# A change to a kernel

A Trainium2 kernel in Tile for eight cores. Each change is traced through the code before it is run; then its result is given, and at the end why.

## The inputs

From the reference program:

~~~python
D_MODEL = 1024
BATCH = 1
SEQ = 2048
DEPTH = 1
HEAD_DIM = 64
FOX_HEADS = 8
FOX_WIDTH = FOX_HEADS * HEAD_DIM
DIFF_HEADS = 4
DIFF_V_DIM = 2 * HEAD_DIM
DIFF_WIDTH = DIFF_HEADS * DIFF_V_DIM
DIFF_QK_WIDTH = DIFF_HEADS * 2 * HEAD_DIM
MIX_WIDTH = FOX_WIDTH + DIFF_WIDTH
D_FF = 4 * D_MODEL
Q_BLOCK = 128
RMS_EPS = 1e-6
FORGET_BIAS_INIT = 3.0
LAMBDA_INIT_STD = 0.1
IN_SPLITS = (FOX_WIDTH, FOX_WIDTH, FOX_WIDTH, FOX_HEADS, DIFF_QK_WIDTH, DIFF_QK_WIDTH, DIFF_WIDTH)
IN_COLS = sum(IN_SPLITS)
kernel_name = "hybrid_fox_diffattn_block"
_drawn_inputs = setup_float32
def setup_float32(seed: int = 0) -> dict:
    key = jax.random.key(0)
    ks = jax.random.split(key, 16)
    f32 = jnp.float32
    def gain(k, n):
        return 1.0 + 0.02 * jax.random.normal(k, (DEPTH, n), f32)
    return {
        "x": jax.random.normal(ks[0], (BATCH, SEQ, D_MODEL), f32),
        "g_pre_mix": gain(ks[1], D_MODEL),
        "w_in": jax.random.normal(ks[2], (DEPTH, D_MODEL, IN_COLS), f32) * D_MODEL ** -0.5,
        "b_forget": FORGET_BIAS_INIT + 0.1 * jax.random.normal(ks[3], (DEPTH, FOX_HEADS), f32),
        "lambda_q1": LAMBDA_INIT_STD * jax.random.normal(ks[4], (DEPTH, HEAD_DIM), f32),
        "lambda_k1": LAMBDA_INIT_STD * jax.random.normal(ks[5], (DEPTH, HEAD_DIM), f32),
        "lambda_q2": LAMBDA_INIT_STD * jax.random.normal(ks[6], (DEPTH, HEAD_DIM), f32),
        "lambda_k2": LAMBDA_INIT_STD * jax.random.normal(ks[7], (DEPTH, HEAD_DIM), f32),
        "g_subln": gain(ks[8], DIFF_V_DIM),
        "w_out": jax.random.normal(ks[9], (DEPTH, MIX_WIDTH, D_MODEL), f32) * MIX_WIDTH ** -0.5,
        "g_post_mix": gain(ks[10], D_MODEL),
        "g_pre_mlp": gain(ks[11], D_MODEL),
        "w_up": jax.random.normal(ks[12], (DEPTH, D_MODEL, D_FF), f32) * D_MODEL ** -0.5,
        "w_down": jax.random.normal(ks[13], (DEPTH, D_FF, D_MODEL), f32) * D_FF ** -0.5,
        "g_post_mlp": gain(ks[14], D_MODEL),
    }
def setup_float32(seed=0):
    import zlib
    import numpy as np
    out = dict(_drawn_inputs(seed))
    spreads = {}
    factors = {'b_forget': 23.312,
     'g_subln': 3.849,
     'g_post_mix': 10.567,
     'g_pre_mlp': 37.481,
     'g_post_mlp': 60.904}
    for name, (base, spread) in spreads.items():
        noise = np.random.default_rng([zlib.crc32(name.encode()), seed]).standard_normal(out[name].shape)
        drawn = base * np.exp(spread * noise) if base else spread * noise
        out[name] = __import__('jax').numpy.asarray(drawn.astype(out[name].dtype))
    for name, factor in factors.items():
        out[name] = (out[name] * factor).astype(out[name].dtype)
    return out
def setup_inputs():
    return {k: jnp.asarray(v).astype(jnp.bfloat16) for k, v in setup_float32(0).items()}
~~~

## The kernel

This version passes the check below. Lines that stand in the diff are not repeated here, as marked.

~~~python
from contextlib import ExitStack
import ml_dtypes
# ... lines 3 to 11 stand in the diff
AX = mybir.AxisListType
F32 = mybir.dt.float32
BF = mybir.dt.bfloat16
GROUPS = [list(range(8))]
P = 128
S = 2048
D = 1024
KD = 8
CH = 512
NCH = 4
NT = 16
FF = 4096
# ... lines 24 to 30 stand in the diff
    nc = tc.nc
    out = outs[0]
    x = ins["x"]
    w_in, w_out, w_up, w_down = ins["w_in"], ins["w_out"], ins["w_up"], ins["w_down"]
    slopes = 4.0 ** -(np.arange(8) // 2 + 1.0)
    pos = np.arange(S)
    t_ident = nc.inline_tensor(np.eye(P, dtype=np.float32), name="c_ident")
# ... lines 38 to 44 stand in the diff
    t_tri = nc.inline_tensor(np.triu(np.ones((NT, NT)), 1).astype(np.float32), name="c_tri")
# ... lines 46 to 57 stand in the diff
        qF = qkp.tile([P, S], BF, name="qF")
        kF = qkp.tile([P, S], BF, name="kF")
        qD = qkp.tile([P, S], BF, name="qD")
        kD = qkp.tile([P, S], BF, name="kD")
        V = pp.tile([P, NT, 194], BF, name="V")
        ident = pp.tile([P, P], F32, name="ident")
        identb = pp.tile([P, P], BF, name="identb")
        mask = pp.tile([P, P], BF, name="mask")
        onesb = pp.tile([P, P], BF, name="onesb")
        tri = pp.tile([NT, NT], F32, name="tri")
        kbias = pp.tile([P, NT], F32, name="kbias")
        negc = pp.tile([P, NT], F32, name="negc")
# ... lines 70 to 75 stand in the diff
        gsub = pp.tile([P, 1], BF, name="gsub")
        lamv = pp.tile([P, 4, 64], BF, name="lamv")
        neglam = pp.tile([P, 1], F32, name="neglam")
        gpost = pp.tile([P, D], BF, name="gpost")
# ... lines 80 to 116 stand in the diff
            nc.sync.dma_start(out=lamv[:, i, :], in_=ins[nme][0:1, :].to_broadcast([P, 64]))
        nc.sync.dma_start(out=gpost[:], in_=ins["g_post_mix"][0:1, :].to_broadcast([P, D]))
        nc.sync.dma_start(out=gpm[:], in_=ins["g_post_mlp"][0:1, :].to_broadcast([P, D]))
        for c in range(2):
            nc.sync.dma_start(out=w_ot[:, c * 4:(c + 1) * 4, :],
                              in_=w_out[0, c * 512:(c + 1) * 512, :].rearrange("(c p) n -> p c n", p=P))
# ... lines 123 to 154 stand in the diff
                                     start=i == 0, stop=i == 1)
            R = rp.tile([P, CH], F32, name="R")
            nc.scalar.activation(out=R[:], in_=rps[:], func=ACT.Ln, scale=1.0 / D, bias=epst[:])
            nc.scalar.activation(out=R[:], in_=R[:], func=ACT.Exp, scale=-0.5)
            rl = rstd[:, j * 4:(j + 1) * 4]
# ... lines 160 to 172 stand in the diff
                for c in range(KD):
                    nc.tensor.matmul(vps[:, i, 0:193], lhsT=xT[j][:, c, o:o + P], rhs=wv[:, c, :], start=c == 0, stop=c == KD - 1)
            for i in range(2):
                t = 2 * t2 + i
# ... lines 177 to 219 stand in the diff
            nc.vector.tensor_scalar(out=w_ot[:, c, :], in0=w_ot[:, c, :], scalar1=gs8[:], scalar2=None, op0=ALU.mult)
        lpr = wk.tile([P, 2, 64], F32, name="lpr", tag="C")
        lsum = sm.tile([P, 2], F32, name="lsum")
        nc.vector.tensor_mul(lpr[:, 0, :], lamv[:, 0, :], lamv[:, 1, :])
        nc.vector.tensor_mul(lpr[:, 1, :], lamv[:, 2, :], lamv[:, 3, :])
# ... lines 225 to 246 stand in the diff
                if kb >= 4 * j:
# ... lines 248 to 254 stand in the diff
                        o = acc[:, qb, :]
                        vv = V[:, kb, 129:194]
# ... lines 257 to 291 stand in the diff
                                           op0=ALU.mult, op1=ALU.add)
            osq = wk.tile([P, 4, 128], F32, name="osq", tag="C")
            nc.vector.tensor_mul(osq[:], o[:], o[:])
            ss4 = sm.tile([P, 4], F32, name="ss4")
            nc.vector.tensor_reduce(out=ss4[:], in_=osq[:], axis=AX.X, op=ALU.add)
            r4 = rstd_of(ss4[:], 128, 4)
            mixr = wk.tile([P, D], BF, name="mixr", tag="A", bufs=2)
# ... lines 299 to 362 stand in the diff
~~~

## The check

Each version is built for the chip and then run in the instruction-level simulator with its race detector on. The run must end, and the outputs must be finite and agree with the reference within bounds. A version can fail by a data race, a semaphore race, a deadlock, NaN or inf, wrong values, a read of memory that it has not written, or a refusal by the build. The simulator fills memory that was never written with NaN and refuses most reads of bytes that still belong to an earlier tile. Tile gives a tile its slot at its first write; tiles of one tag take their slots in the order in which the code first writes them, while other ready work may be reordered; a deadlock over slots is found when the kernel is built.

## Change 1, to the kernel above

~~~diff
--- before.py
+++ after.py
@@ -3,9 +3,11 @@
 import numpy as np
 import concourse.bass as bass
 from concourse import mybir
-from concourse.kernels.custom_comms.mesh import (
-    tile_mesh_allgather_device,
-    tile_mesh_alltoall_device,
+from concourse.kernels.custom_comms.mesh import tile_mesh_alltoall_device
+from concourse.libnrt import (
+    PhysicalAddress,
+    get_dma_mask_from_physical,
+    logical_to_physical_core_id,
 )
 ACT = mybir.ActivationFunctionType
 ALU = mybir.AluOpType
@@ -24,7 +26,7 @@
 NF = 32
 EPS = 1e-6
 LAM_INIT = 0.2
-W_EARLY = 8
+AUG = 67
 def input_shard_spec():
     return {}
 def kernel(tc, ins, outs):
@@ -38,7 +40,7 @@
     t_identb = nc.inline_tensor(np.eye(P).astype(ml_dtypes.bfloat16), name="c_identb")
     keep = np.where(np.arange(P)[None, :] >= np.arange(P)[:, None], 3.0e38, 0.0)
     t_mask = nc.inline_tensor(keep.astype(ml_dtypes.bfloat16), name="c_mask")
-    qrow = np.stack([-8.0 * np.outer(slopes, pos // P * P), -8.0 * np.outer(slopes, pos % P)], 1)
+    qrow = np.stack([-8.0 * np.outer(slopes, pos // P * P), -8.0 * np.outer(slopes, pos % P), np.zeros((8, S))], 1)
     t_qrow = nc.inline_tensor(qrow.astype(ml_dtypes.bfloat16), name="c_qrow")
     kb = slopes[:, None, None] * (np.arange(P)[None, :, None] + P * np.arange(NT)[None, None, :])
     t_kbias = nc.inline_tensor(kb.astype(np.float32), name="c_kbias")
@@ -46,12 +48,14 @@
     with ExitStack() as st:
         pp = st.enter_context(tc.sbuf_pool(name="pp", bufs=1))
         dr = st.enter_context(tc.tile_pool(name="dr", bufs=1, space=bass.MemoryType.DRAM))
-        pid_s = nc.sync.partition_id()
-        pid_a = nc.scalar.partition_id()
-        pid_g = nc.gpsimd.partition_id()
+        psS = st.enter_context(tc.psum_pool(name="psS", bufs=2))
+        ps1 = st.enter_context(tc.psum_pool(name="ps1", bufs=1))
+        def bank(tag, shape, dt=F32):
+            if tag == "sc":
+                return psS.tile(shape, dt, name="sc", tag="sc")
+            return ps1.tile(shape, dt, name=tag, tag=tag)
         nc.scalar.preload_act_table_set("natural_log_exp_and_others")
         w_upt = pp.tile([P, KD, FF], BF, name="w_upt")
-        w_dn1 = pp.tile([P, W_EARLY, D], BF, name="w_dn1")
         w_ot = pp.tile([P, KD, D], BF, name="w_ot")
         qkx = ExitStack()
         qkp = qkx.enter_context(tc.sbuf_pool(name="qkp", bufs=1, side="right"))
@@ -70,6 +74,7 @@
         rstd = pp.tile([P, NT], F32, name="rstd")
         fl = pp.tile([P, NT], F32, name="fl")
         epst = pp.tile([P, 1], F32, name="epst")
+        mhalf = pp.tile([P, 4], F32, name="mhalf")
         bft = pp.tile([P, 1], BF, name="bft")
         gpre = pp.tile([P, KD], BF, name="gpre")
         gmlp = pp.tile([P, KD], BF, name="gmlp")
@@ -80,37 +85,46 @@
         gpm = pp.tile([P, D], BF, name="gpm")
         sendA = pp.tile([P, 8, 192], BF, name="send")
         recvA = pp.tile([P, 8, 192], BF, name="recv")
+        wk = st.enter_context(tc.sbuf_pool(name="wk", bufs=1, reuse_waits="tile"))
+        ppool = st.enter_context(tc.sbuf_pool(name="ppool", bufs=4, reuse_waits="tile"))
+        sm = st.enter_context(tc.sbuf_pool(name="sm", bufs=3, reuse_waits="tile"))
         early = ExitStack()
         ep = early.enter_context(tc.sbuf_pool(name="ep", bufs=1))
+        rp = early.enter_context(tc.sbuf_pool(name="rp", bufs=2))
         wqk = ep.tile([P, KD, 256], BF, name="wqk")
         wv = ep.tile([P, KD, 193], BF, name="wv")
         xT = [ep.tile([P, KD, CH], BF, name=f"xT{j}") for j in range(NCH)]
         def wcol(c0, step, n, pid):
             return w_in[0, :, bass.ds(pid * step + c0, n)].rearrange("(c p) n -> p c n", p=P)
-        nc.scalar.dma_start(out=wqk[:, :, 0:64], in_=wcol(0, 64, 64, pid_a))
-        nc.scalar.dma_start(out=wqk[:, :, 64:128], in_=wcol(1544, 64, 64, pid_a))
-        nc.scalar.dma_start(out=wqk[:, :, 128:192], in_=wcol(512, 64, 64, pid_a))
-        nc.scalar.dma_start(out=wqk[:, :, 192:256], in_=wcol(2056, 64, 64, pid_a))
-        for j in range(NCH):
+        def load_xt(j):
             nc.sync.dma_start_transpose(out=xT[j][:], in_=x[0, j * CH:(j + 1) * CH, :])
-        nc.gpsimd.dma_start(out=gpre[:], in_=ins["g_pre_mix"][0].rearrange("(c p) -> p c", p=P))
-        nc.gpsimd.dma_start(out=wv[:, :, 0:128],
-                            in_=w_in[0, :, bass.ds((pid_g // 2) * 128 + 2568, 128)].rearrange("(c p) n -> p c n", p=P))
-        nc.gpsimd.dma_start(out=wv[:, :, 128:192], in_=wcol(1024, 64, 64, pid_g))
-        nc.gpsimd.dma_start(out=wv[:, :, 192:193], in_=wcol(1536, 1, 1, pid_g))
-        nc.gpsimd.dma_start(out=ident[:], in_=t_ident[:, :])
-        nc.gpsimd.dma_start(out=identb[:], in_=t_identb[:, :])
-        nc.gpsimd.dma_start(out=mask[:], in_=t_mask[:, :])
-        nc.gpsimd.dma_start(out=tri[:], in_=t_tri[:, :])
-        nc.gpsimd.dma_start(out=kbias[:], in_=t_kbias[bass.ds(pid_g, 1), :, :].rearrange("o p t -> (o p) t"))
-        nc.gpsimd.dma_start(out=qD[64:66, :], in_=t_qrow[bass.ds(pid_g, 1), :, :].rearrange("o p t -> (o p) t"))
-        nc.gpsimd.dma_start(out=bft[:], in_=ins["b_forget"][:, bass.ds(pid_g, 1)].to_broadcast([P, 1]))
         nc.gpsimd.memset(onesb[:], 1.0)
+        load_xt(0)
+        pid_s = nc.sync.partition_id()
+        pid_a = nc.scalar.partition_id()
+        nc.scalar.dma_start(out=gpre[:], in_=ins["g_pre_mix"][0].rearrange("(c p) -> p c", p=P))
+        for w0, c0 in ((0, 0), (64, 1544), (128, 512), (192, 2056)):
+            nc.sync.dma_start(out=wqk[:, :, w0:w0 + 64], in_=wcol(c0, 64, 64, pid_s))
+        load_xt(1)
+        load_xt(2)
+        nc.sync.dma_start(out=wv[:, :, 0:128],
+                          in_=w_in[0, :, bass.ds((pid_s // 2) * 128 + 2568, 128)].rearrange("(c p) n -> p c n", p=P))
+        nc.sync.dma_start(out=wv[:, :, 128:192], in_=wcol(1024, 64, 64, pid_s))
+        load_xt(3)
+        nc.sync.dma_start(out=wv[:, :, 192:193], in_=wcol(1536, 1, 1, pid_s))
+        nc.scalar.dma_start(out=kbias[:], in_=t_kbias[bass.ds(pid_a, 1), :, :].rearrange("o p t -> (o p) t"))
+        nc.scalar.dma_start(out=qD[64:AUG, :], in_=t_qrow[bass.ds(pid_a, 1), :, :].rearrange("o p t -> (o p) t"))
+        nc.scalar.dma_start(out=bft[:], in_=ins["b_forget"][:, bass.ds(pid_a, 1)].to_broadcast([P, 1]))
+        nc.scalar.dma_start(out=mask[:], in_=t_mask[:, :])
+        nc.scalar.dma_start(out=ident[:], in_=t_ident[:, :])
+        nc.scalar.dma_start(out=tri[:], in_=t_tri[:, :])
         nc.gpsimd.memset(epst[:], EPS)
-        nc.gpsimd.memset(kF[64:66, :], 1.0)
-        nc.gpsimd.memset(kD[64:66, :], 1.0)
+        nc.gpsimd.memset(mhalf[:], -0.5)
+        nc.gpsimd.memset(kD[64:AUG, :], 1.0)
+        nc.gpsimd.memset(kF[64:AUG, :], 1.0)
         nc.gpsimd.memset(V[:, :, 0:1], 1.0)
         nc.gpsimd.memset(V[:, :, 193:194], 1.0)
+        nc.sync.dma_start(out=identb[:], in_=t_identb[:, :])
         nc.sync.dma_start(out=gsub[:], in_=ins["g_subln"][0].rearrange("(p o) -> p o", o=1))
         nc.sync.dma_start(out=gmlp[:], in_=ins["g_pre_mlp"][0].rearrange("(c p) -> p c", p=P))
         for i, nme in enumerate(("lambda_q1", "lambda_k1", "lambda_q2", "lambda_k2")):
@@ -123,32 +137,25 @@
         for q in range(4):
             nc.sync.dma_start(out=w_upt[:, :, q * 1024:(q + 1) * 1024],
                               in_=w_up[0, :, q * 1024:(q + 1) * 1024].rearrange("(c p) n -> p c n", p=P))
-        for q in range(W_EARLY // 4):
-            nc.sync.dma_start(out=w_dn1[:, q * 4:(q + 1) * 4, :],
-                              in_=w_down[0, q * 512:(q + 1) * 512, :].rearrange("(c p) n -> p c n", p=P))
-        ips = ExitStack()
-        psq = ips.enter_context(tc.psum_pool(name="psq", bufs=3))
-        psr = ips.enter_context(tc.psum_pool(name="psr", bufs=1))
-        psv = ips.enter_context(tc.psum_pool(name="psv", bufs=2))
-        pss = ips.enter_context(tc.psum_pool(name="pss", bufs=1))
-        sqp = ips.enter_context(tc.sbuf_pool(name="sqp", bufs=1))
-        rp = ips.enter_context(tc.sbuf_pool(name="rp", bufs=2))
-        for c in range(KD):
-            nc.vector.tensor_scalar(out=wqk[:, c, :], in0=wqk[:, c, :], scalar1=gpre[:, c:c + 1], scalar2=None, op0=ALU.mult)
-        for c in range(KD):
-            nc.vector.tensor_scalar(out=wv[:, c, :], in0=wv[:, c, :], scalar1=gpre[:, c:c + 1], scalar2=None, op0=ALU.mult)
+        warm = bank("d0", [P, P])
+        for i in range(56):
+            nc.tensor.matmul(warm[:], lhsT=onesb[:], rhs=onesb[:], start=True, stop=True, skip_group_check=True)
+        def fold_gain(w):
+            for c in range(KD):
+                nc.vector.tensor_scalar(out=w[:, c, :], in0=w[:, c, :], scalar1=gpre[:, c:c + 1], scalar2=None, op0=ALU.mult)
+        fold_gain(wqk)
         for j in range(NCH):
             cs = slice(j * CH, (j + 1) * CH)
-            sq = sqp.tile([P, KD, CH], BF, name="sq")
+            sq = ep.tile([P, KD, CH], BF, name="sq")
             nc.scalar.activation(out=sq[:, 0:4, :], in_=xT[j][:, 0:4, :], func=ACT.Square)
             nc.vector.tensor_mul(sq[:, 4:8, :], xT[j][:, 4:8, :], xT[j][:, 4:8, :])
             nc.vector.tensor_add(sq[:, 0:4, :], sq[:, 0:4, :], sq[:, 4:8, :])
             sq2 = rp.tile([P, 2, CH], BF, name="sq2")
             nc.vector.tensor_add(sq2[:], sq[:, 0:2, :], sq[:, 2:4, :])
-            rps = psr.tile([P, CH], F32, name="rps")
+            rps = bank("u", [P, CH])
             for i in range(2):
                 nc.tensor.matmul(rps[:], lhsT=onesb[:], rhs=sq2[:, i, :], start=i == 0, stop=i == 1)
-            rlp = pss.tile([P, 4], F32, name="rlp")
+            rlp = bank("f", [P, 4])
             for t in range(4):
                 for i in range(2):
                     nc.tensor.matmul(rlp[:, t:t + 1], lhsT=sq2[:, i, t * P:(t + 1) * P], rhs=onesb[:, 0:1],
@@ -160,13 +167,14 @@
             nc.scalar.activation(out=rl, in_=rlp[:], func=ACT.Ln, scale=1.0 / D, bias=epst[:])
             nc.scalar.activation(out=rl, in_=rl, func=ACT.Exp, scale=-0.5)
             for (w0, tf, td) in ((0, qF, qD), (128, kF, kD)):
-                ps = psq.tile([P, CH], F32, name="qkps")
+                ps = bank("sc", [P, CH])
                 for c in range(KD):
                     nc.tensor.matmul(ps[:], lhsT=wqk[:, c, w0:w0 + 128], rhs=xT[j][:, c, :], start=c == 0, stop=c == KD - 1)
                 nc.vector.tensor_mul(tf[0:64, cs], ps[0:64, :], R[0:64, :])
                 nc.vector.tensor_mul(td[0:64, cs], ps[64:128, :], R[64:128, :])
+        fold_gain(wv)
         for t2 in range(NT // 2):
-            vps = psv.tile([P, 2, 256], F32, name="vps")
+            vps = bank(f"y{t2 % 2}", [P, 2, 256])
             for i in range(2):
                 t = 2 * t2 + i
                 j, o = t // 4, (t % 4) * P
@@ -177,43 +185,41 @@
                 nc.vector.tensor_scalar(out=V[:, t, 1:193], in0=vps[:, i, 0:192], scalar1=rstd[:, t:t + 1], scalar2=None, op0=ALU.mult)
             nc.vector.tensor_tensor(out=fl[:, 2 * t2:2 * t2 + 2].unsqueeze(2), in0=vps[:, :, 192:193],
                                     in1=rstd[:, 2 * t2:2 * t2 + 2].unsqueeze(2), op=ALU.mult)
-        f2 = rp.tile([P, NT], F32, name="f2")
+        f2 = sm.tile([P, NT], F32, name="f2")
         nc.vector.tensor_scalar(out=fl[:], in0=fl[:], scalar1=bft[:], scalar2=None, op0=ALU.add)
         nc.scalar.activation(out=f2[:], in_=fl[:], func=ACT.Abs)
         nc.scalar.activation(out=f2[:], in_=f2[:], func=ACT.Exp, scale=-1.0)
         nc.scalar.activation(out=f2[:], in_=f2[:], func=ACT.Ln, bias=1.0)
         nc.vector.scalar_tensor_tensor(out=fl[:], in0=fl[:], scalar=0.0, in1=f2[:], op0=ALU.min, op1=ALU.subtract)
-        ctp = pss.tile([NT, P], F32, name="rlp")
+        ctp = bank("f", [NT, P])
         nc.tensor.transpose(ctp[:], fl[:], ident[:])
-        lfT = rp.tile([NT, P], F32, name="lfT")
-        one16 = rp.tile([NT, P], F32, name="one16")
-        cT = rp.tile([NT, P], F32, name="cT")
-        hl = rp.tile([NT, 2, P], BF, name="hl")
+        lfT = wk.tile([NT, P], F32, name="lfT", tag="xr")
+        one16 = wk.tile([NT, P], F32, name="one16", tag="C")
+        cT = wk.tile([NT, P], F32, name="cT", tag="B")
+        cR = wk.tile([NT, P], F32, name="cR", tag="A", bufs=2)
+        hl = wk.tile([NT, 3, P], BF, name="hl", tag="A", bufs=2)
         nc.gpsimd.memset(one16[:], 1.0)
         nc.vector.tensor_copy(lfT[:], ctp[:])
         nc.vector.tensor_tensor_scan(out=cT[:], data0=one16[:], data1=lfT[:], initial=0.0, op0=ALU.mult, op1=ALU.add)
-        pfp = pss.tile([NT, 1], F32, name="rlp")
+        pfp = bank("f", [NT, 1])
         nc.tensor.matmul(pfp[:], lhsT=tri[:], rhs=cT[:, P - 1:P], start=True, stop=True)
         nc.vector.tensor_scalar(out=cT[:], in0=cT[:], scalar1=pfp[:], scalar2=None, op0=ALU.add)
         nc.vector.tensor_scalar(out=hl[:, 0, :], in0=cT[:], scalar1=8.0, scalar2=None, op0=ALU.mult)
-        nc.vector.scalar_tensor_tensor(out=hl[:, 1, :], in0=cT[:], scalar=8.0, in1=hl[:, 0, :], op0=ALU.mult, op1=ALU.subtract)
-        cdr = dr.tile([2, S], BF, name="cdr")
-        nc.sync.dma_start(out=cdr[:, :].rearrange("h (t q) -> t h q", q=P), in_=hl[:])
-        nc.sync.dma_start(out=qF[64:66, :], in_=cdr[:, :])
-        cnp = pss.tile([P, NT], F32, name="rlp")
+        nc.vector.scalar_tensor_tensor(out=cR[:], in0=cT[:], scalar=8.0, in1=hl[:, 0, :], op0=ALU.mult, op1=ALU.subtract)
+        nc.vector.tensor_copy(hl[:, 1, :], cR[:])
+        nc.vector.tensor_tensor(out=hl[:, 2, :], in0=cR[:], in1=hl[:, 1, :], op=ALU.subtract)
+        cdr = dr.tile([3, S], BF, name="cdr")
+        nc.scalar.dma_start(out=cdr[:, :].rearrange("h (t q) -> t h q", q=P), in_=hl[:])
+        nc.scalar.dma_start(out=qF[64:AUG, :], in_=cdr[:, :])
+        cnp = bank("f", [P, NT])
         nc.tensor.transpose(cnp[:], cT[:], ident[0:NT, 0:NT])
         nc.vector.tensor_scalar(out=negc[:], in0=cnp[:], scalar1=-1.0, scalar2=None, op0=ALU.mult)
-        ips.close()
         early.close()
         lp = st.enter_context(tc.sbuf_pool(name="lp", bufs=1, reuse_waits="tile"))
-        wk = st.enter_context(tc.sbuf_pool(name="wk", bufs=1, reuse_waits="tile"))
-        ppool = st.enter_context(tc.sbuf_pool(name="ppool", bufs=4, reuse_waits="tile"))
-        sm = st.enter_context(tc.sbuf_pool(name="sm", bufs=3, reuse_waits="tile"))
-        w_dn2 = lp.tile([P, NF - W_EARLY, D], BF, name="w_dn2")
-        for q in range((NF - W_EARLY) // 4):
-            r0 = (W_EARLY + q * 4) * P
-            nc.sync.dma_start(out=w_dn2[:, q * 4:(q + 1) * 4, :],
-                              in_=w_down[0, r0:r0 + 512, :].rearrange("(c p) n -> p c n", p=P))
+        w_dn = lp.tile([P, NF, D], BF, name="w_dn")
+        for q in range(NF // 4):
+            nc.sync.dma_start(out=w_dn[:, q * 4:(q + 1) * 4, :],
+                              in_=w_down[0, q * 512:(q + 1) * 512, :].rearrange("(c p) n -> p c n", p=P))
         gs8 = sm.tile([P, 1], F32, name="gs8")
         nc.vector.tensor_scalar(out=gs8[:], in0=gsub[:], scalar1=1.0 - LAM_INIT, scalar2=None, op0=ALU.mult)
         for c in range(4, 8):
@@ -225,22 +231,17 @@
         nc.vector.tensor_reduce(out=lsum[:], in_=lpr[:], axis=AX.X, op=ALU.add)
         nc.scalar.activation(out=lsum[:], in_=lsum[:], func=ACT.Exp)
         nc.vector.tensor_scalar(out=neglam[:], in0=lsum[:, 1:2], scalar1=lsum[:, 0:1], scalar2=-LAM_INIT, op0=ALU.subtract, op1=ALU.add)
-        psS = st.enter_context(tc.psum_pool(name="psS", bufs=2))
-        psF = st.enter_context(tc.psum_pool(name="psF", bufs=1))
-        psD = st.enter_context(tc.psum_pool(name="psD", bufs=1))
-        psU = st.enter_context(tc.psum_pool(name="psU", bufs=1))
-        psY = st.enter_context(tc.psum_pool(name="psY", bufs=1))
         def attention(j, diff, send):
             qT, kT, bias = (qD, kD, kbias) if diff else (qF, kF, negc)
             if diff:
-                acc = psD.tile([P, 2, 512], F32, name="accD")
+                acc = [bank("d0", [P, 2, 129]), bank("d1", [P, 2, 129])]
             else:
-                acc = psF.tile([P, 4, 65], F32, name="accF")
+                acc = bank("f", [P, 4, 65])
             for kb in range(4 * j + 4):
                 d = max(0, kb - 4 * j)
                 q0 = d * P
-                sc = psS.tile([P, CH], F32, name="sc")
-                nc.tensor.matmul(sc[:, q0:], lhsT=kT[0:66, kb * P:(kb + 1) * P], rhs=qT[0:66, j * CH + q0:(j + 1) * CH],
+                sc = bank("sc", [P, CH])
+                nc.tensor.matmul(sc[:, q0:], lhsT=kT[0:AUG, kb * P:(kb + 1) * P], rhs=qT[0:AUG, j * CH + q0:(j + 1) * CH],
                                  start=True, stop=True)
                 pt = ppool.tile([P, CH], BF, name="pt")
                 nc.scalar.activation(out=pt[:, q0:], in_=sc[:, q0:], func=ACT.Exp, scale=0.125, bias=bias[:, kb:kb + 1])
@@ -248,7 +249,7 @@
                     nc.vector.tensor_tensor(out=pt[:, q0:q0 + P], in0=pt[:, q0:q0 + P], in1=mask[:], op=ALU.min)
                 for qb in range(d, 4):
                     if diff:
-                        o = acc[:, qb // 2, (qb % 2) * 129:(qb % 2) * 129 + 129]
+                        o = acc[qb // 2][:, qb % 2, :]
                         vv = V[:, kb, 0:129]
                         first = kb == 0 and qb % 2 == 0
                     else:
@@ -257,35 +258,36 @@
                         first = kb == 0 and qb == 0
                     nc.tensor.matmul(o, lhsT=pt[:, qb * P:(qb + 1) * P], rhs=vv, start=first, stop=kb == 4 * j + qb,
                                      skip_group_check=True)
-            rec = sm.tile([P, 4], F32, name="rec")
             b0 = (j % 2) * 4
             if diff:
-                a = acc[:, :, 0:258].rearrange("p a (b c) -> p a b c", c=129)
-                r4 = rec[:].rearrange("p (a b) -> p a b", a=2).unsqueeze(3)
-                nc.vector.reciprocal(out=r4, in_=a[:, :, :, 0:1])
-                nc.vector.tensor_tensor(out=send[:, b0:b0 + 4, 64:192].rearrange("p (a b) c -> p a b c", a=2),
-                                        in0=a[:, :, :, 1:129], in1=r4.to_broadcast([P, 2, 2, 128]), op=ALU.mult)
+                for a in range(2):
+                    rec = sm.tile([P, 2, 1], F32, name="rec2")
+                    nc.vector.reciprocal(out=rec[:], in_=acc[a][:, :, 0:1])
+                    nc.vector.tensor_tensor(out=send[:, b0 + 2 * a:b0 + 2 * a + 2, 64:192], in0=acc[a][:, :, 1:129],
+                                            in1=rec[:].to_broadcast([P, 2, 128]), op=ALU.mult)
             else:
-                r4 = rec[:].unsqueeze(2)
-                nc.vector.reciprocal(out=r4, in_=acc[:, :, 64:65])
+                rec = sm.tile([P, 4, 1], F32, name="rec")
+                nc.vector.reciprocal(out=rec[:], in_=acc[:, :, 64:65])
                 nc.vector.tensor_tensor(out=send[:, b0:b0 + 4, 0:64], in0=acc[:, :, 0:64],
-                                        in1=r4.to_broadcast([P, 4, 64]), op=ALU.mult)
-        for j, diff in ((0, 1), (1, 1), (0, 0), (1, 0)):
-            attention(j, diff, sendA)
-        tile_mesh_alltoall_device(tc, recvA[:], sendA[:], replica_groups=GROUPS)
-        sendB = pp.tile([P, 8, 192], BF, name="send")
-        for j, diff in ((2, 1), (2, 0), (3, 1), (3, 0)):
-            attention(j, diff, sendB)
-        qkx.close()
-        evp = st.enter_context(tc.sbuf_pool(name="evp", bufs=1, side="right", reuse_waits="tile"))
+                                        in1=rec[:].to_broadcast([P, 4, 64]), op=ALU.mult)
         def rstd_of(ss, n, w):
             r = sm.tile([P, w], F32, name=f"rst{w}")
-            nc.scalar.activation(out=r[:], in_=ss, func=ACT.Ln, scale=1.0 / n, bias=epst[:])
-            nc.scalar.activation(out=r[:], in_=r[:], func=ACT.Exp, scale=-0.5)
+            nc.gpsimd.tensor_scalar(out=r[:], in0=ss, scalar1=1.0 / n, scalar2=EPS, op0=ALU.mult, op1=ALU.add)
+            nc.gpsimd.tensor_tensor(out=r[:], in0=r[:], in1=mhalf[:, 0:w], op=ALU.pow)
             return r
-        def rows(h, recv):
-            xr = wk.tile([P, D], BF, name="xr")
+        def load_rows(h):
+            xr = wk.tile([P, D], BF, name="xr", tag="xr")
             nc.sync.dma_start(out=xr[:], in_=x[0, bass.ds(pid_s * P + h * 1024, P), :])
+            return xr
+        def sumsq(halves, w=512):
+            ss = sm.tile([P, 2], F32, name="ss")
+            for n, ap in enumerate(halves):
+                junk = wk.tile([P, w], BF, name="junk", tag="C")
+                nc.scalar.activation(out=junk[:], in_=ap, func=ACT.Square, accum_out=ss[:, n:n + 1])
+            s1 = sm.tile([P, 1], F32, name="s1")
+            nc.gpsimd.tensor_add(s1[:], ss[:, 0:1], ss[:, 1:2])
+            return s1
+        def outproj(h, recv, xr, yb):
             o = wk.tile([P, 4, 128], F32, name="o", tag="A", bufs=2)
             rv = recv[:].rearrange("p (h n) c -> p h n c", n=2)
             nc.vector.scalar_tensor_tensor(out=o[:], in0=rv[:, :, 1, 64:192], scalar=neglam[:], in1=rv[:, :, 0, 64:192],
@@ -299,64 +301,98 @@
             nc.gpsimd.tensor_copy(mixr[:, 0:512].rearrange("p (h c) -> p h c", h=8), recv[:, :, 0:64])
             nc.vector.tensor_tensor(out=mixr[:, 512:1024].rearrange("p (h c) -> p h c", h=4), in0=o[:],
                                     in1=r4[:].unsqueeze(2).to_broadcast([P, 4, 128]), op=ALU.mult)
-            tps = psU.tile([P, KD, P], BF, name="u")
+            tps = bank("u", [P, KD, P], BF)
             for c in range(KD):
                 nc.tensor.transpose(tps[:, c, :], mixr[:, c * P:(c + 1) * P], identb[:])
             mixT = wk.tile([P, KD, P], BF, name="mixT", tag="B")
             nc.vector.tensor_copy(mixT[:], tps[:])
-            mps = psY.tile([P, D], F32, name="y")
+            mps = [bank(yb[n], [P, 512]) for n in range(2)]
             for n in range(2):
                 for c in range(KD):
-                    nc.tensor.matmul(mps[:, n * 512:(n + 1) * 512], lhsT=mixT[:, c, :], rhs=w_ot[:, c, n * 512:(n + 1) * 512],
+                    nc.tensor.matmul(mps[n][:], lhsT=mixT[:, c, :], rhs=w_ot[:, c, n * 512:(n + 1) * 512],
                                      start=c == 0, stop=c == KD - 1)
-            junk = wk.tile([P, D], BF, name="junk", tag="C")
-            ss = sm.tile([P, 1], F32, name="ss")
-            nc.scalar.activation(out=junk[:], in_=mps[:], func=ACT.Square, accum_out=ss[:])
-            r1 = rstd_of(ss[:], D, 1)
+            r1 = rstd_of(sumsq([m[:] for m in mps])[:], D, 1)
             x1 = wk.tile([P, D], BF, name="x1", bufs=2)
-            nc.vector.scalar_tensor_tensor(out=x1[:], in0=mps[:], scalar=r1[:], in1=gpost[:], op0=ALU.mult, op1=ALU.mult)
+            for n in range(2):
+                hs = slice(n * 512, (n + 1) * 512)
+                nc.vector.scalar_tensor_tensor(out=x1[:, hs], in0=mps[n][:], scalar=r1[:], in1=gpost[:, hs], op0=ALU.mult, op1=ALU.mult)
             nc.vector.tensor_add(x1[:], x1[:], xr[:])
-            junk2 = wk.tile([P, D], BF, name="junk", tag="C")
-            ss2 = sm.tile([P, 1], F32, name="ss2")
-            nc.scalar.activation(out=junk2[:], in_=x1[:], func=ACT.Square, accum_out=ss2[:])
-            r2 = rstd_of(ss2[:], D, 1)
+            r2 = rstd_of(sumsq([x1[:, 0:512], x1[:, 512:1024]])[:], D, 1)
             x1b = wk.tile([P, D], BF, name="x1b", tag="A", bufs=2)
             nc.vector.tensor_scalar(out=x1b[:], in0=x1[:], scalar1=r2[:], scalar2=None, op0=ALU.mult)
-            tps2 = psU.tile([P, KD, P], BF, name="u")
+            tps2 = bank("u", [P, KD, P], BF)
             for c in range(KD):
                 nc.tensor.transpose(tps2[:, c, :], x1b[:, c * P:(c + 1) * P], identb[:])
             hT = wk.tile([P, KD, P], BF, name="hT", tag="B")
-            for c in range(KD):
-                nc.vector.tensor_scalar(out=hT[:, c, :], in0=tps2[:, c, :], scalar1=gmlp[:, c:c + 1], scalar2=None, op0=ALU.mult)
+            nc.vector.tensor_tensor(out=hT[:], in0=tps2[:], in1=gmlp[:].unsqueeze(2).to_broadcast([P, KD, P]), op=ALU.mult)
+            return x1, hT
+        def up(hT, tags, on_dve):
             u = wk.tile([P, NF, P], BF, name="u_sb")
             for g in range(NF // 4):
-                ups = psU.tile([P, 4, P], F32, name="u")
+                ups = bank(tags[g % len(tags)], [P, 4, P])
                 for fi in range(4):
                     f = g * 4 + fi
                     for c in range(KD):
                         nc.tensor.matmul(ups[:, fi, :], lhsT=w_upt[:, c, f * P:(f + 1) * P], rhs=hT[:, c, :],
                                          start=c == 0, stop=c == KD - 1)
                 rl = wk.tile([P, 4, P], BF, name="rl", bufs=2)
-                nc.scalar.activation(out=rl[:], in_=ups[:], func=ACT.Relu)
+                if on_dve:
+                    nc.vector.tensor_scalar(out=rl[:], in0=ups[:], scalar1=0.0, scalar2=None, op0=ALU.max)
+                else:
+                    nc.scalar.activation(out=rl[:], in_=ups[:], func=ACT.Relu)
                 nc.vector.tensor_mul(u[:, g * 4:(g + 1) * 4, :], rl[:], rl[:])
-            yps = psY.tile([P, D], F32, name="y")
-            for f in range(NF):
-                wd = w_dn1[:, f, :] if f < W_EARLY else w_dn2[:, f - W_EARLY, :]
-                for n in range(2):
-                    nc.tensor.matmul(yps[:, n * 512:(n + 1) * 512], lhsT=u[:, f, :], rhs=wd[:, n * 512:(n + 1) * 512],
+            return u
+        def down(u, yb):
+            yps = [bank(yb[n], [P, 512]) for n in range(2)]
+            for n in range(2):
+                for f in range(NF):
+                    nc.tensor.matmul(yps[n][:], lhsT=u[:, f, :], rhs=w_dn[:, f, n * 512:(n + 1) * 512],
                                      start=f == 0, stop=f == NF - 1)
-            junk3 = wk.tile([P, D], BF, name="junk", tag="C")
-            ss3 = sm.tile([P, 1], F32, name="ss3")
-            nc.scalar.activation(out=junk3[:], in_=yps[:], func=ACT.Square, accum_out=ss3[:])
-            r3 = rstd_of(ss3[:], D, 1)
-            t3 = wk.tile([P, D], BF, name="t3", tag="A", bufs=2)
-            nc.vector.scalar_tensor_tensor(out=t3[:], in0=yps[:], scalar=r3[:], in1=gpm[:], op0=ALU.mult, op1=ALU.mult)
-            yo = wk.tile([P, D], BF, name="yo", tag="A", bufs=2)
-            nc.vector.tensor_add(yo[:], t3[:], x1[:])
-            ev = evp.tile([P, 8, D], BF, name="ev")
-            tile_mesh_allgather_device(tc, ev[:], yo[:], "R p c -> S p R c", replica_groups=GROUPS)
-            nc.sync.dma_start(out=out[0, h * 1024:(h + 1) * 1024, :].rearrange("(r p) d -> p r d", p=P), in_=ev[:])
-        rows(0, recvA)
+            return yps
+        def final(h, yps, x1):
+            r3 = rstd_of(sumsq([y[:] for y in yps])[:], D, 1)
+            yo = wk.tile([P, 2, 512], BF, name="yo", tag="A", bufs=2)
+            for n in range(2):
+                hs = slice(n * 512, (n + 1) * 512)
+                nc.vector.scalar_tensor_tensor(out=yo[:, n, :], in0=yps[n][:], scalar=r3[:], in1=gpm[:, hs], op0=ALU.mult, op1=ALU.mult)
+                nc.vector.tensor_add(yo[:, n, :], yo[:, n, :], x1[:, hs])
+            ev = evp.tile([P, 8, 2, 512], BF, name="ev")
+            with tc.collective(replica_groups=GROUPS, shared_outs=[ev[:]], sems=2) as cc:
+                for arm in tc.SwitchCoreId([mybir.EngineType.Pool], n=512):
+                    rank = arm.logical % 8
+                    dst = logical_to_physical_core_id(arm.logical - rank, arm.node_id_4, trn_type="TRN2")
+                    pa = PhysicalAddress.from_phys(dst, node_id=arm.node_id_4)
+                    for n in range(2):
+                        cc.remote_dma(ev[:, rank, n, :], yo[:, n, :], remote_sem=cc.sems[n], pid=pa.pnc, routing_id=pa.rid,
+                                      dma_engine_mask=get_dma_mask_from_physical(arm.pa.phys, dst))
+                    if rank == 0:
+                        for n in range(2):
+                            inc = sum(bin(get_dma_mask_from_physical(
+                                logical_to_physical_core_id(arm.logical + r, arm.node_id_4, trn_type="TRN2"), dst)).count("1")
+                                for r in range(8))
+                            cc.wait_inc(cc.sems[n], inc, acquire=[ev[:, :, n, :]])
+            for n in range(2):
+                nc.sync.dma_start(out=out[0, h * 1024:(h + 1) * 1024, n * 512:(n + 1) * 512].rearrange("(r p) d -> p r d", p=P),
+                                  in_=ev[:, :, n, :])
+        for j, diff in ((0, 1), (1, 1), (0, 0), (1, 0)):
+            attention(j, diff, sendA)
+        tile_mesh_alltoall_device(tc, recvA[:], sendA[:], replica_groups=GROUPS)
+        sendB = pp.tile([P, 8, 192], BF, name="send")
+        xrA = load_rows(0)
+        xrB = load_rows(1)
+        attention(2, 1, sendB)
+        attention(2, 0, sendB)
+        x1A, hTA = outproj(0, recvA, xrA, ("y0", "y1"))
         recvB = pp.tile([P, 8, 192], BF, name="recv")
+        attention(3, 1, sendB)
+        attention(3, 0, sendB)
+        qkx.close()
+        evp = st.enter_context(tc.sbuf_pool(name="evp", bufs=1, side="right", reuse_waits="tile"))
         tile_mesh_alltoall_device(tc, recvB[:], sendB[:], replica_groups=GROUPS)
-        rows(1, recvB)
+        uA = up(hTA, ("u", "sc", "sc"), True)
+        x1B, hTB = outproj(1, recvB, xrB, ("d0", "d1"))
+        yA = down(uA, ("y0", "y1"))
+        final(0, yA, x1A)
+        uB = up(hTB, ("u", "sc", "sc"), False)
+        yB = down(uB, ("d0", "d1"))
+        final(1, yB, x1B)
~~~

### Trace

1. Hunks in order.
 - Imports: the allgather goes; physical-address helpers enter. `W_EARLY` goes, `AUG = 67` enters. `qrow` gains a zero row.
 - Pools: PSUM becomes `psS` (tag sc, 2) and `ps1` (one bank per tag). `w_dn1` goes, `mhalf` enters. `wk`, `ppool`, `sm` open before `ep`.
 - Loads: moved among the sync, scalar and gpsimd queues. Memsets cover rows 64 to 66.
 - Projection: 56 warm matmuls, `fold_gain`, and `bank` tags sc, u, f, y0, y1.
 - Forget gate: scratch in `wk` tags; `cR`; `hl` has three rows.
 - `w_dn` is one tile. Difference attention uses d0 and d1.
 - Tail: split into `load_rows`, `outproj`, `up`, `down`, `final`; rstd on gpsimd by pow; a hand-written gather replaces the allgather.

2. PSUM count: sc 2, d0, d1, f, u, y0, y1 make 8 banks. Largest tiles: `[P, CH]` F32 is 2048 B; `[P, KD, P]` BF is 2048 B; `[P, 4, P]` F32 is 2048 B; `[P, 2, 256]` F32 is 2048 B. Each is exactly one bank or less, so the eight fit.

3. SBUF after `early.close()`, per partition, padded to 32 B. pp: 65536 + 16384 + 6208 + 1280 (ident, identb, mask, onesb) + 64 (tri) + 256 (kbias, negc, rstd, fl) + 224 (seven small tiles) + 512 + 4096 + 6144 = 100704. qkp 16384. wk: xr 2048, C 2048, B 2048, A 4096, x1 4096, u_sb 8192, rl 2048 = 24576. ppool 4096. sm: f2 64 plus nine of 32, times 3 = 1056. w_dn 65536. The total is 212352, against about 208 KiB: about 500 B spare on the printed shapes. Before the close, ep is 4096 + 3088 (3104 padded) + 32768 + 8192 and rp is 8192, less than w_dn. `evp` needs 8·2·512·2 = 16384, exactly what qkp gives back. It fits, narrowly.

4. Who writes rows 64 to 66? `qD[64:AUG]` gets three rows from `t_qrow`, the third zero. `kD` and `kF` get ones. `qF[64:AUG]` comes from `cdr`, whose `[3, S]` is written from `hl`, rows 0, 1 and 2 all written. The matmul reads 0:67. hl0 + hl1 + hl2 restores 8·c more exactly than two terms. `negc` subtracts the same c. Values hold.

5. Does a two-block accumulator lose sums? For diff, `first = kb == 0 and qb % 2 == 0`. At kb=0, d=0 for every j: qb=0 starts bank d0 and clears its bits, qb=1 finds clear bits and overwrites columns 129 to 257; qb=2 and 3 do the same in d1. Per the Trainium skill's PSUM page, first_mm clears the bank's bits only, and disjoint columns are a stated idiom. At kb=4j+3, d=3 and only qb=3 adds. Right.

6. Slots with one buffer. Tag xr: lfT, xrA, xrB. xrB's load needs the add in `outproj(0)`, which needs recvA, xrA and w_ot, all issued earlier; nothing it needs is issued after xrB on sync. Tag B: cT, mixT(A), hT(A), mixT(B), hT(B). hT(A) is last read in `up(hTA)`, written before `outproj(1)`. Tag u_sb: uA is read by `down(uA)`, before `up(hTB)`. x1 has two slots for x1A and x1B.

7. Tag A with two slots: hl, cR, then o, mixr, x1b, o, mixr, x1b, yo, yo. x1b(A) takes o(A)'s slot, read last by mixr. yo(1) follows yo(0) and x1b(B), whose readers precede it. No cycle. PSUM order: outproj(0) takes y0, y1 after vps; outproj(1) takes d0, d1 after attention(3, 1); down(uA) reuses y0, y1 after x1A; final(1) follows down(uB) on d0, d1. Every earlier reader is earlier in code.

8. Warm matmuls read `onesb`, memset by gpsimd before them; d0 is never read from them and the next d0 tile starts with first_mm. `identb` is now loaded on sync before the first transpose that uses it, in outproj. No unwritten read.

9. Is rstd legal on gpsimd? `ss` operands are ss4 and s1, in SBUF; `mhalf[:, 0:w]` has w of 1 or 4, memset to -0.5. PSUM is not touched: the Square passes run on ScalarE with accum_out to SBUF. (ss/n + EPS)^-0.5 equals the old exp/ln form. The Trainium skill does not say whether pow is offered for a two-tensor instruction there; nothing printed refuses it.

10. `hT` multiplies PSUM `tps2` by `gmlp` broadcast: one PSUM input, SBUF output. The DVE ReLU has one PSUM input. The c loop and the broadcast index the same [p, c]. The `send` slices b0+2a to b0+2a+2 match qb = 2a, 2a+1.

11. The gather. Each arm computes `dst` from `arm.logical - rank`, that is rank 0 of the group, and sends `yo[:, n, :]` into `ev[:, rank, n, :]` there. Rank 0 waits per half for the sum of its eight senders' mask bits, with `acquire=[ev[:, :, n, :]]`, before the store of that half. One semaphore per half, so neither half can fill the other's count. The second `final` refills ev; its senders need rank 0's readiness, which `tc.collective` owns through `shared_outs`.

12. What do ranks 1 to 7 hold in ev? No arm writes their ev and no wait stands there, yet every core runs `nc.sync.dma_start(out=out[0, ...], in_=ev[:, :, n, :])`. Their bytes are the former qF to kD region, not the result. Only rank 0's `out` is right. The printed check does not say whether seven other copies are compared; the kernel replicates inputs through an empty shard spec and treats rank 0's output as the one result. `shared_outs=[ev[:]]` declares the tile as written by the collective on every core. This stays the open point.

13. Weighing. Space, banks, slots, operands and arithmetic close. The riskiest new access is the store of `ev` on ranks other than 0; on rank 0 it closes at `cc.wait_inc(cc.sems[n], inc, acquire=[ev[:, :, n, :]])`. If the other cores were judged, the failure would be stale data or wrong values. The forecast is a pass on rank 0's output, with that reservation.

Verdict before the run: it passes the check (chance of passing: 60 in 100).

### Result

The version read memory that it had not written, or went out of bounds.

~~~text
concourse.bass_interp.WorkerFailure: Worker process crashed during simulation: 7 (exit code 1)
Worker 7 raised RuntimeError: Attempt to read data for sbuf tensor ev_1892 (id: 211) accessed memory that's potentially conflicting with
- qF_111 (line 62, id: 8)
- kF_112 (line 63, id: 9)
- qD_113 (line 64, id: 10)
- kD_114 (line 65, 
~~~

## Why change 1 failed

Another version passed the same check. Against the failing version:

~~~diff
--- before.py
+++ after.py
@@ -356,8 +356,7 @@
                 hs = slice(n * 512, (n + 1) * 512)
                 nc.vector.scalar_tensor_tensor(out=yo[:, n, :], in0=yps[n][:], scalar=r3[:], in1=gpm[:, hs], op0=ALU.mult, op1=ALU.mult)
                 nc.vector.tensor_add(yo[:, n, :], yo[:, n, :], x1[:, hs])
-            ev = evp.tile([P, 8, 2, 512], BF, name="ev")
-            with tc.collective(replica_groups=GROUPS, shared_outs=[ev[:]], sems=2) as cc:
+            with tc.collective(replica_groups=GROUPS, shared_outs=[ev[:]], sems=2, alternate_barrier_sems=True) as cc:
                 for arm in tc.SwitchCoreId([mybir.EngineType.Pool], n=512):
                     rank = arm.logical % 8
                     dst = logical_to_physical_core_id(arm.logical - rank, arm.node_id_4, trn_type="TRN2")
@@ -388,6 +387,8 @@
         attention(3, 0, sendB)
         qkx.close()
         evp = st.enter_context(tc.sbuf_pool(name="evp", bufs=1, side="right", reuse_waits="tile"))
+        ev = evp.tile([P, 8, 2, 512], BF, name="ev")
+        nc.gpsimd.memset(ev[:], 0.0)
         tile_mesh_alltoall_device(tc, recvB[:], sendB[:], replica_groups=GROUPS)
         uA = up(hTA, ("u", "sc", "sc"), True)
         x1B, hTB = outproj(1, recvB, xrB, ("d0", "d1"))
~~~

The message says worker 7's read of `ev` met bytes that still belonged to `qF`, `kF`, `qD`, `kD`. Those tiles leave with `qkx.close()`, and `evp` opens on the same right side. Nothing local ever writes `ev`: every arm pushes `yo[:, n, :]` to `dst`, the physical core of `arm.logical - rank`, which is rank 0. `cc.wait_inc(...)`, with its `acquire`, stands under `if rank == 0:` only. The join after the arms pads the count on the other cores, so their stores wait as well, but padding brings no bytes. Yet every core runs `nc.sync.dma_start(out=out[0, ...], in_=ev[:, :, n, :])`. On worker 7, rank 6, the stores of the two halves cover 16384 bytes per partition, 8192 each, that no one wrote under the name `ev`. The rule comes from the message and the stated check: most reads of bytes still held by an earlier tile are refused, and this one was.

The repair hoists `ev` out of `final` and adds `nc.gpsimd.memset(ev[:], 0.0)`, so each core writes its own `ev` before its own stores. That removes the unwritten read; ranks 1 to 7 now store zeros, not the result. `alternate_barrier_sems=True` does not bear on this message.

On a chip the store would move stale bytes into `out` on ranks 1 to 7. Rank 0 is unaffected by this, so if only rank 0's output counts, as the passing version suggests, the objection is likely the checker's alone; not run on a chip.

The trace in hindsight. Step 12 reached the place and went past it. It wrote "No arm writes their ev and no wait stands there, yet every core runs" the store, then asked only which copies are compared. The question of legality was already largely settled by the check's text: the simulator "refuses most reads of bytes that still belong to an earlier tile", on any core. Step 3 had even noted that `evp` gets exactly what `qkp` gives back. Step 12's claim that `shared_outs=[ev[:]]` declares the tile as written was assumed; no printed line supports it, and the message shows that, whatever it declares, it did not make the bytes `ev`'s own on worker 7. Step 12's "no wait stands there" is also inexact: a read after the join waits for the largest count over the arms on every core, but on ranks 1 to 7 that wait covers no arrival.

Step 8's "No unwritten read" covered only its own places. Step 13 then ranked the point as a reservation although it held on every schedule for seven cores. Step 11's account of the readiness for the second `final` rests on `tc.collective` without a printed line. Step 3's 212352 counts four `[P, NT]` F32 tiles at 64 B and recounts correctly on its own items.

To carry over. When a full allgather is replaced by a push to one core, check on each other core what writes the receive tile before the store that all cores still execute. A tile that takes over a closed pool's bytes needs a local write or an acquired arrival there before most reads of it.
